# Two-layer transformer step with four attention branches and gated feed-forward blocks

A Trainium2 kernel in Tile, and a series of changes to it. Each change is traced through the code, then its result is given.

The kernel takes 512 prompt rows and 64 sample rows through two layers, each a feed-forward block, a mixing block with four attention branches, and a second feed-forward block. Most weights arrive by DMA in `raw` tiles; `wload` splits each into a `hi` and a `lo` tile of the six-slot `whl` tag, and TensorE sums three products of the split weights and activations in PSUM. `mix` keeps a long-lived pool `mix` open around two stage pools, `mix0` and `mix1`; the class `Pool` chooses between them by tag, with slot counts from `BUFS`. In the second stage `merge` takes turns among the generators `diff`, `wout` and `dsa`, so their code is interleaved at each `yield`. Tile orders accesses to each tile and hands out the slots of a tag in code order.

## The inputs

The reference program's inputs, by name, type and shape:

~~~text
x_prompt: float32 [1, 512, 1024]
x_sample: float32 [1, 64, 1024]
cache_mla: float32 [2, 1, 1024, 160]
cache_dsa: float32 [2, 1, 1024, 192]
cache_sb: float32 [2, 1, 1024, 4, 128]
cache_diff: float32 [2, 1, 1024, 4, 128]
norm_ff1: float32 [2, 1024]
w_ff1_gate: float32 [2, 1024, 2816]
w_ff1_up: float32 [2, 1024, 2816]
w_ff1_down: float32 [2, 2816, 1024]
norm_mix: float32 [2, 1024]
w_in: float32 [2, 1024, 2920]
mla_q_norm: float32 [2, 256]
mla_w_qb: float32 [2, 256, 384]
mla_kv_norm: float32 [2, 128]
mla_w_kvb: float32 [2, 128, 512]
diff_lambda: float32 [2, 4, 32]
diff_norm: float32 [2, 64]
w_out: float32 [2, 1024, 1024]
norm_ff2: float32 [2, 1024]
w_ff2_gate: float32 [2, 1024, 2816]
w_ff2_up: float32 [2, 1024, 2816]
w_ff2_down: float32 [2, 2816, 1024]
final_norm: float32 [1024]
~~~

## The kernel

This version passes the check below. Parts that the changes do not touch are left out, as marked.

~~~python
import math
from contextlib import ExitStack, contextmanager
import numpy as np
import concourse.bass as bass
import concourse.tile as tile
from concourse import mybir
from concourse.masks import make_identity
F32 = mybir.dt.float32
F32R = mybir.dt.float32r
AF = mybir.ActivationFunctionType
ALU = mybir.AluOpType
AX = mybir.AxisListType
PSUM = bass.MemoryType.PSUM
D = 1024
KC = 8
NP_, NS = 512, 64
NT = NP_ + NS
HALF = NT // 2
PAST = 1024
LS = PAST + NS
DFF = 2816
EPS = 1e-6
NEG = -1e30
SENT = -3e38
DEPTH = 2
TT = [(0, 128), (128, 128), (256, 128), (384, 128), (512, 64)]
FF_GROUPS = (range(0, 8), range(8, 16), range(16, 22))
class Builder:
    def __init__(self, tc, ctx, ins, outs):
        self.tc, self.nc, self.i, self.o = tc, tc.nc, ins, outs
        self.n = 0
        pool = lambda name, bufs, **kw: ctx.enter_context(tc.tile_pool(name=name, bufs=bufs, **kw))
# ... lines 33 to 35 left out
        self.xT = self.xp.tile([128, KC, NT], F32, tag="xT", name="xT")
        self.raw = pool("raw", 3)
        self.whl = pool("whl", 6)
        self.pQ = pool("pQ", 1, space=PSUM)
        self.pT = pool("pT", 2, space=PSUM)
        self.pO = pool("pO", 1, space=PSUM)
        self.dr = pool("dr", 1, space=bass.MemoryType.DRAM)
    def name(self, s):
        self.n += 1
        return f"{s}_{self.n}"
    def t(self, pool, shape, dt=F32, tag="t"):
        return pool.tile(shape, dt, tag=tag, name=self.name(tag))
    def psF(self):
        return self.t(self.pA, [128, 2, 512], tag="psF")
    def psA(self):
        return self.t(self.pA, [128, 512], tag="psA")
    def psT(self):
        return self.t(self.pT, [128, 512], tag="psT")
    def psQ(self):
        return self.t(self.pQ, [128, 512], tag="psQ")
    def psO(self):
        return self.t(self.pO, [128, 512], tag="psO")
    def psG(self):
        return self.t(self.pG, [128, 512], tag="psG")
    @contextmanager
    def psum(self, a, g=0):
        with ExitStack() as st:
            self.pA = st.enter_context(self.tc.tile_pool(name="pA", bufs=a, space=PSUM, reuse_waits="tile"))
            if g:
                self.pG = st.enter_context(self.tc.tile_pool(name="pG", bufs=g, space=PSUM, reuse_waits="tile"))
            yield
    def evac(self, k, out, in_):
        if k % 2:
            self.nc.scalar.copy(out, in_)
        else:
            self.nc.vector.tensor_copy(out, in_)
    def scaled(self, out, in_, scale):
        self.nc.scalar.activation(out, in_, AF.Copy, scale=scale)
    def transpose(self, out, in_):
        rows = in_.shape[0]
        self.nc.tensor.transpose(out, in_, self.ident[:rows, :rows])
    def consts(self):
        nc, cp, I = self.nc, self.cp, self.i
        C = lambda name, shape, dt=F32: cp.tile(shape, dt, tag=name, name=name)
        tmp = self.tc.tile_pool(name="tmpc", bufs=1, side="right")
        tp = tmp.__enter__()
        T = lambda name, shape: tp.tile(shape, F32, tag=name, name=name)
# ... lines 83 to 160 left out
    def load_x(self):
        nc = self.nc
        with self.tc.tile_pool(name="xin", bufs=1) as p:
            self.sq = lambda: self.t(p, [128, NT], tag="sq")
            xt = p.tile([128, 5, D], F32, tag="xt", name="xt")
# ... lines 166 to 180 left out
    def lnexp(self):
        return self.tc.keep_in_program_order(self.nc.scalar.preload_act_table_set("natural_log_exp_and_others")).ins
    def rsq(self, pool, out, ss, ninv, tag):
# ... lines 184 to 193 left out
        nc.vector.tensor_tensor(out, out, t, ALU.mult)
    def begin_norm(self, key, l):
        g0 = self.gidx[key, l] if key else None
        self.nrm = dict(g=g0, c=0)
# ... lines 198 to 214 left out
    def end_norm(self, tp=None):
# ... lines 216 to 223 left out
        self.r = r
        if tp is None:
            return
        R = self.t(tp, [128, NT], tag="R")
        p0, p1 = self.psQ(), self.psO()
        for tt, (t0, m) in enumerate(TT):
            dg = self.t(tp, [128, 128], tag="diag")
            nc.vector.tensor_scalar(dg[:m, :m], self.ident[:m, :m], r[:m, tt:tt + 1], None, ALU.mult)
            out = p1[:, 0:64] if tt == 4 else p0[:, t0:t0 + 128]
            nc.tensor.matmul(out, self.ones[:m, :], dg[:m, :m], start=True, stop=True)
        nc.scalar.copy(R[:, 0:512], p0)
        nc.scalar.copy(R[:, 512:576], p1[:, 0:64])
        self.R = R
    def wload(self, srcs, n, eng=None):
        raw = self.t(self.raw, [128, 1024], tag="raw")
        hi = self.t(self.whl, [128, 1024], F32R, tag="whl")
        lo = self.t(self.whl, [128, 1024], F32R, tag="whl")
        for view, src in srcs(raw):
            self.nc.sync.dma_start(view, src)
        self.nc.scalar.copy(hi[:, 0:n], raw[:, 0:n])
        (eng or self.nc.vector).tensor_tensor(lo[:, 0:n], raw[:, 0:n], hi[:, 0:n], ALU.subtract)
        return hi, lo
    def strip(self, w, r0, nk, c0):
        f = lambda raw: [(raw[:, 0:nk * 128].rearrange("p (c n) -> p c n", c=nk),
                          w[r0:r0 + nk * 128, c0:c0 + 128].rearrange("(c p) n -> p c n", p=128))]
        hi, lo = self.wload(f, nk * 128)
        v = lambda x: [x[:, c * 128:c * 128 + 128] for c in range(nk)]
        return v(hi), v(lo)
    def mm3(self, ps, wh, wl, ah, al):
        nc = self.nc
        n = len(wh)
        hs = [slice(0, HALF), slice(HALF, NT)]
        for c in range(n):
            for p, (w, a) in enumerate(((wh, ah), (wh, al), (wl, ah))):
                for j in range(2):
                    nc.tensor.matmul(ps[:, j, 0:HALF], w[c], a(c)[:, hs[j]], start=(c == 0 and p == 0),
                                     stop=(c == n - 1 and p == 2))
    def ff(self, l, wg, wu, wd, nxt, spill=None):
        nc, I = self.nc, self.i
        wg, wu, wd = I[wg][l], I[wu][l], I[wd][l]
        aH, aL = self.aH, self.aL
        j2 = lambda x: x.rearrange("p (j n) -> p j n", j=2)
        with (self.psum(2), self.tc.tile_pool(name="ffh", bufs=10, reuse_waits="tile") as hp,
              self.tc.tile_pool(name="fft", bufs=2, reuse_waits="tile") as tp):
            self.sq = lambda: self.t(tp, [128, NT], tag="sq")
            self.end_norm(tp)
            R2 = j2(self.R)
            for gi, grp in enumerate(FF_GROUPS):
                H = {}
                for f in grp:
                    pss = []
                    for w in (wg, wu):
                        wh, wl = self.strip(w, 0, KC, f * 128)
                        ps = self.psF()
                        self.mm3(ps, wh, wl, lambda c: aH[:, c, :], lambda c: aL[:, c, :])
                        pss.append(ps)
                    g = self.t(tp, [128, NT], tag="g")
                    u = self.t(tp, [128, NT], tag="u")
                    nc.vector.tensor_tensor(j2(g), pss[0][:, :, 0:HALF], R2, ALU.mult)
                    nc.scalar.activation(g, g, AF.Silu)
                    nc.vector.tensor_tensor(j2(u), pss[1][:, :, 0:HALF], R2, ALU.mult)
                    nc.vector.tensor_tensor(u, u, g, ALU.mult)
                    h = self.t(hp, [128, 2, NT], F32R, tag="h")
                    nc.scalar.copy(h[:, 0, :], u)
                    nc.vector.tensor_tensor(h[:, 1, :], u, h[:, 0, :], ALU.subtract)
                    H[f] = h
                last = gi == len(FF_GROUPS) - 1
                if last:
                    self.begin_norm(*nxt)
                fs = list(grp)
                for m in range(KC):
                    wh, wl = self.strip(wd, fs[0] * 128, len(fs), m * 128)
                    ps = self.psF()
                    self.mm3(ps, wh, wl, lambda c: H[fs[c]][:, 0, :], lambda c: H[fs[c]][:, 1, :])
                    xv = self.xT[:, m, :]
                    nc.vector.scalar_tensor_tensor(j2(xv), ps[:, :, 0:HALF], 0.5, j2(xv), ALU.mult, ALU.add)
                    if last:
                        self.norm_chunk(m)
                        if spill is not None:
                            nc.sync.dma_start(spill[:, m, :], xv)
    def rope(self, out1, out2, x, tt, m, nh, half, scale, pool=False):
        nc = self.nc
        tab = self.rope64 if half == 32 else self.rope32
        n = nh * 2 * half
        view = lambda t: t[:m, 0:n].rearrange("p (a d) -> p a d", d=half)
        if pool:
            xs = self.t(self.mp, [128, 256], tag="gx")
            self.scaled(view(xs), x, scale)
            x = view(xs)
        ts = []
        for k in range(2):
            t = self.t(self.mp, [128, 256], tag="rt")
            cs = tab[:m, tt, k:k + 1, :].to_broadcast([m, nh * 2, half])
            if pool:
                nc.gpsimd.tensor_tensor(view(t), x, cs, ALU.mult)
            else:
                nc.vector.scalar_tensor_tensor(view(t), x, scale, cs, ALU.mult, ALU.mult)
            ts.append(t[:m, 0:n].rearrange("p (a b d) -> p a b d", b=2, d=half))
        nc.gpsimd.tensor_tensor(out1, ts[0][:, :, 0, :], ts[1][:, :, 1, :], ALU.subtract)
        nc.gpsimd.tensor_tensor(out2, ts[0][:, :, 1, :], ts[1][:, :, 0, :], ALU.add)
    def ropeh(self, out, x, tt, m, nh, half, scale, pool=False):
        o = out.rearrange("p (a b d) -> p a b d", b=2, d=half)
        self.rope(o[:, :, 0, :], o[:, :, 1, :], x.rearrange("p (a d) -> p a d", d=half), tt, m, nh, half, scale, pool)
    def win(self, c0, n, segs=None, tts=range(5), eng=None):
        nc = self.nc
        w = self.i["w_in"][self.l]
        segs = segs or [(c0, n)]
        n = sum(s[1] for s in segs)
        per = 1024 // n
        tiles = []
        for k0 in range(0, KC, per):
            nk = min(per, KC - k0)
            def srcs(raw, k0=k0, nk=nk):
                v = raw[:, 0:nk * n].rearrange("p (c n) -> p c n", c=nk)
                o = 0
                res = []
                for s, ln in segs:
                    res.append((v[:, :, o:o + ln],
                                w[k0 * 128:(k0 + nk) * 128, s:s + ln].rearrange("(c p) n -> p c n", p=128)))
                    o += ln
                return res
            hi, lo = self.wload(srcs, nk * n, eng or nc.gpsimd)
            for c in range(nk):
                tiles.append((hi[:, c * n:c * n + n], lo[:, c * n:c * n + n]))
        for tt in tts:
            t0, m = TT[tt]
            ps = self.psG()
            for c in range(KC):
                hi, lo = tiles[c]
                a, b = self.aH[:, c, t0:t0 + m], self.aL[:, c, t0:t0 + m]
                nc.tensor.matmul(ps[:m, 0:n], a, hi, start=(c == 0), stop=False)
                nc.tensor.matmul(ps[:m, 0:n], a, lo, start=False, stop=False)
                nc.tensor.matmul(ps[:m, 0:n], b, hi, start=False, stop=(c == KC - 1))
            yield tt, m, ps[:m, 0:n], self.r[:m, tt:tt + 1]
    def op(self, dt=F32):
        return self.t(self.mp, [128, 1152], dt, tag="op")
    def big(self, dt=F32, alt=False):
        return self.t(self.mp, [128, 1152], dt, tag="Pb" if alt else "P")
    def pair(self, alt=False):
        return self.big(alt=alt)[:, 0:1024].rearrange("p (a n) -> p a n", a=2)
    def four(self, pool, tag, dt=F32):
        t = self.t(pool, [128, KC, NT], dt, tag=tag)
        v = t.rearrange("p (s c) n -> p s (c n)", c=2)
        return [v[:, s, :] for s in range(4)]
# ... lines 368 to 381 left out
    def kstack_new(self, src, m, tt, kp, ks):
        sp = self.split64(src.rearrange("p (a d) -> p a d", a=1), m, 1, True)
        ps = self.psQ()
        for j in range(2):
            self.transpose(ps[:, j * 128:j * 128 + m], sp[j][:m, 0:128].bitcast(F32))
        if tt == 4:
            for j in range(2):
                self.nc.scalar.copy(ks[j][:, PAST:LS], ps[:, j * 128:j * 128 + m])
        else:
            self.nc.scalar.copy(kp.rearrange("p (a n) -> p a n", a=2)[:, :, tt * 128:tt * 128 + 128],
                                ps[:, 0:256].rearrange("p (a n) -> p a n", a=2))
    def kstack_cache(self, raw, ks):
        for g in range(2):
            sp = self.split64(raw[:, g * 4:g * 4 + 4, :], 128, 4, True)
            for j in range(2):
                ps = self.psQ()
                for b in range(4):
                    self.transpose(ps[:, b * 128:b * 128 + 128], sp[j][:, b * 128:b * 128 + 128].bitcast(F32))
                self.evac(j, ks[j][:, g * 512:g * 512 + 512], ps)
    def kT_cache(self, src, dst):
        for g in range(2):
            ps = self.psQ()
            for b in range(4):
                self.transpose(ps[:, b * 128:b * 128 + 128], src(4 * g + b))
            self.evac(g, dst[:, g * 512:g * 512 + 512], ps)
    def q64(self, src, m, scale=1.0):
        s = self.split64(src.rearrange("p (a d) -> p a d", d=64), m, 4, False, scale)
        ps = self.psQ()
        for h in range(4):
            self.transpose(ps[:, h * m:h * m + m], s[:m, h * 128:h * 128 + 128].bitcast(F32))
        q = self.t(self.mp, [128, 512], F32R, tag="qT")
        self.nc.scalar.copy(q[:, 0:4 * m], ps[:, 0:4 * m])
        return q
    def softmax_pair(self, scores, L, mask=True, alt=False):
        nc = self.nc
        P = self.pair(alt)
# ... lines 418 to 444 left out
    def put_o(self, o, c, t0, m, src, p0=0, p1=128):
        hi, lo = (x[p0:p1, c, t0:t0 + m] for x in o)
        self.nc.scalar.copy(hi, src)
        self.nc.vector.tensor_tensor(lo, src, hi, ALU.subtract)
    def new_o(self):
        return [self.op(F32R).rearrange("p (c n) -> p c n", c=2) for _ in range(2)]
    def sample_scores(self, mms, alt=False):
        bank = self.psG if alt else self.psA
        out = [(bank(), slice(0, 512)), (bank(), slice(512, 1024)), (self.psT()[:, 0:64], slice(PAST, LS))]
        for ps, s in out:
            mms(ps, s)
        return out
    def softmax_sample(self, regs, alt=False):
        nc = self.nc
        mx = self.t(self.mp, [128, 3], tag="mx")
        for k, (ps, _) in enumerate(regs):
            nc.vector.tensor_reduce(mx[:, k:k + 1], ps, AX.X, ALU.max)
        m1 = self.t(self.mp, [128, 1], tag="m1")
        nc.vector.tensor_reduce(m1, mx, AX.X, ALU.max, negate=True)
        P = self.big(alt=alt)
        sm = self.t(self.mp, [128, 3], tag="sm")
        for k, (ps, s) in enumerate(regs):
            nc.scalar.activation(P[:, s], ps, AF.Exp, bias=m1, accum_out=sm[:, k:k + 1])
        s1 = self.t(self.mp, [128, 1], tag="s1")
        nc.vector.tensor_reduce(s1, sm, AX.X, ALU.add)
        nc.vector.reciprocal(s1, s1)
        return P, s1
    def pT_sample(self, P, alt=False):
        t = self.big(alt=alt)
        for g in range(3):
            ps = self.psT()
            nb = 4 if g < 2 else 1
            for b in range(nb):
                k0 = (g * 4 + b) * 128
                w = min(128, LS - k0)
                self.transpose(ps[:w, b * 128:b * 128 + 128], P[:, k0:k0 + w])
            if g < 2:
                self.evac(g, t[:, g * 512:g * 512 + 512], ps)
            else:
                self.evac(g, t[:64, 1024:1152], ps[:64, 0:128])
        return t.rearrange("p (b n) -> p b n", n=128)
    def av_sample(self, out, PT, Vc, Vn):
        for j in range(8):
            self.nc.tensor.matmul(out, Vc(j), PT[:, j, :], start=(j == 0), stop=False)
        self.nc.tensor.matmul(out, Vn, PT[0:64, 8, :], start=False, stop=True)
    def mix(self, l, nxt):
        nc = self.nc
        with self.psum(2, 2), self.tc.tile_pool(name="mix", bufs=1, reuse_waits="tile") as p:
            pools = [p]
            class Pool:
                def tile(_, shape, dt, tag, name):
                    q = pools[1] if tag in STAGE[self.stage] else p
                    return q.tile(shape, dt, tag=tag, name=name, bufs=BUFS.get(tag, 1))
            self.mp = Pool()
            self.l = l
            self.dq = {k: self.dr.tile([NT, w], F32, tag=f"q{k}{l}", name=f"q{k}{l}")
                       for k, w in (("a", 384), ("b", 256), ("c", 256), ("d", 256))}
            run = lambda *gens: self.merge(*gens)
            o_a, o_b, o_c, o_d = [], [], [], []
            self.stage = 0
            with self.tc.tile_pool(name="mix0", bufs=1, reuse_waits="tile") as p0:
                pools[1:] = [p0]
                self.end_norm()
                self.index()
                run(self.mla(o_a))
                self.proj_sb()
                run(self.stick(o_c))
                self.proj_diff()
                self.proj_dsa()
                sel = self.topk_prompt(), self.topk_sample()
            self.stage = 1
            with self.tc.tile_pool(name="mix1", bufs=1, reuse_waits="tile") as p1:
                pools[1:] = [p1]
                self.reload_x()
                run(self.diff(o_d), self.wout([(0, o_a), (2, o_c)]), self.dsa(o_b, sel[1]))
                self.sq = lambda: self.big()[:, 0:NT]
                self.begin_norm(*nxt)
                run(self.wout([(1, o_b), (3, o_d)], True))
    def reload_x(self):
        self.xT = self.t(self.xp, [128, KC, NT], tag="xT")
        for c in range(0, KC, 2):
            self.nc.sync.dma_start(self.xT[:, c:c + 2, :], self.xs[:, c:c + 2, :])
    def rows(self, key, tt):
        return (self.o[key + "_s"][self.l, 0] if tt == 4 else
                self.o[key + "_p"][self.l, 0, tt * 128:tt * 128 + 128])
    def index(self):
        nc, I, l = self.nc, self.i, self.l
        t = lambda shape, dt=F32, tag="t": self.t(self.mp, shape, dt, tag)
        wqb = self.op()[:, 0:768].rearrange("p (c n) -> p c n", c=2)
        wq = I["mla_w_qb"][l].rearrange("(c p) (h d) -> p c h d", p=128, d=96)
        for c in range(2):
            nc.sync.dma_start(wqb[:, c, 0:256].rearrange("p (h d) -> p h d", d=64), wq[:, c, :, 0:64])
            nc.sync.dma_start(wqb[:, c, 256:384].rearrange("p (h d) -> p h d", d=32), wq[:, c, :, 64:96])
        cqT = self.op().rearrange("p (c n) -> p c n", c=2)
        cidx = self.big()[:, 0:512].rearrange("p (b d) -> p b d", b=8)
        nc.sync.dma_start(cidx, I["cache_dsa"][l, 0][:, 128:192].rearrange("(b p) d -> p b d", p=128))
        kip = self.op(F32R)[:, 0:1024]
        kis = [self.op(F32R) for _ in range(2)]
        self.kstack_cache(cidx, kis)
        wi = t([128, 5, 8], tag="wi")
        stat = t([128, 5, 2], tag="stat")
        nc.vector.memset(stat, 1.0)
        g0 = self.gidx["mla_q_norm", l]
        for tt, m, ps, r in self.win(0, 0, [(1312, 72), (0, 256)], eng=nc.vector):
            ki = t([128, 64], tag="ki")
            self.ropeh(ki[:m], ps[:, 0:64], tt, m, 1, 32, r)
            nc.sync.dma_start(self.rows("dsa", tt)[:, 128:192], ki[:m])
            self.kstack_new(ki[:m], m, tt, kip, kis)
            nc.vector.tensor_scalar(wi[:m, tt, :], ps[:, 64:72], r, 8 ** -0.5, ALU.mult, ALU.mult)
            cq = t([128, 256], tag="gq")
            self.scaled(cq[:m], ps[:, 72:328], r)
            junk = t([128, 256], tag="gx")
            nc.scalar.activation(junk[:m], cq[:m], AF.Square, accum_out=stat[:m, tt, 0:1])
            pt = self.psQ()
            for c in range(2):
                self.transpose(pt[:, c * 128:c * 128 + m], cq[:m, c * 128:c * 128 + 128])
            for c in range(2):
                self.scaled(cqT[:, c, tt * 128:tt * 128 + m], pt[:, c * 128:c * 128 + m],
                            self.gcol[:, g0 + c:g0 + c + 1])
        mrow = self.mrow = []
        for tt, m, ps, r in self.win(256, 288, eng=nc.vector):
            mr = t([128, 160], tag="mrow")
            mrow.append(mr)
            self.scaled(mr[:m, 0:128], ps[:, 0:128], r)
            junk = t([128, 256], tag="gx")
            nc.scalar.activation(junk[:m, 0:128], mr[:m, 0:128], AF.Square, accum_out=stat[:m, tt, 1:2])
            self.ropeh(mr[:m, 128:160], ps[:, 128:160], tt, m, 1, 16, r)
            q = t([128, 256], tag="gq")
            self.ropeh(q[:m, 0:128], ps[:, 160:288], tt, m, 2, 32, r)
            nc.sync.dma_start(self.dq["b"][tt * 128:tt * 128 + m, 0:128], q[:m, 0:128])
        nc.vector.tensor_scalar(stat[:, :, 0], stat[:, :, 0], 0.5, None, ALU.mult)
        rr = self.rr = t([128, 5, 2], tag="rr")
        self.rsq(self.mp, rr, stat, 1.0 / 128, "mr")
        for tt, (t0, m) in enumerate(TT):
            pg = self.psQ()
            for c in range(2):
                nc.tensor.matmul(pg[:m, 0:384], cqT[:, c, t0:t0 + m], wqb[:, c, :], start=(c == 0), stop=(c == 1))
            q = t([128, 4, 96], tag="qm")
            rq = rr[:m, tt, 0:1]
            self.scaled(q[:m, :, 0:64], pg[:m, 0:256].rearrange("p (h d) -> p h d", d=64), rq)
            self.rope(q[:m, :, 64:80], q[:m, :, 80:96], pg[:m, 256:384].rearrange("p (a d) -> p a d", d=16), tt, m, 4,
                      16, rq)
            nc.sync.dma_start(self.dq["a"][t0:t0 + m, :], q[:m].rearrange("p h d -> p (h d)"))
        S = self.S = [None] + [t([128, 128 * (i + 1)], tag=f"S{i}") for i in range(1, 4)]
        acc = self.op()
        ws = t([128, 4], tag="ws")
        nc.vector.tensor_copy(ws[0:64], wi[0:64, 4, 0:8:2])
        nc.vector.tensor_copy(ws[64:128], wi[0:64, 4, 1:8:2])
        for hb in range(2):
            for tt, m, ps, r in self.win(800 + 256 * hb, 256, tts=range(1, 5), eng=nc.vector):
                q = t([128, 256], tag="gq")
                self.ropeh(q[:m], ps, tt, m, 4, 32, r)
                qT = self.q64(q[:m], m)
                if tt < 4:
                    L = 128 * (tt + 1)
                    for j in range(4):
                        h = hb * 4 + j
                        pa = self.psA()
                        for k in range(2):
                            nc.tensor.matmul(pa[:, 0:L], qT[:, j * 128:j * 128 + 128], kip[:, k * 512:k * 512 + L],
                                             start=(k == 0), stop=(k == 1))
                        rl = t([128, 512], tag="PT")
                        nc.scalar.activation(rl[:, 0:L], pa[:, 0:L], AF.Relu)
                        w = wi[:, tt, h:h + 1]
                        if h == 0:
                            nc.vector.tensor_scalar(S[tt], rl[:, 0:L], w, None, ALU.mult)
                        else:
                            nc.vector.scalar_tensor_tensor(S[tt], rl[:, 0:L], w, S[tt], ALU.mult, ALU.add)
                else:
                    for pr in range(2):
                        lhs = qT[:, pr * 128:pr * 128 + 128]
                        def mms(out, s):
                            for k in range(2):
                                nc.tensor.matmul(out, lhs, kis[k][:, s], start=(k == 0), stop=(k == 1))
# ... lines 619 to 628 left out
        HS = LS // 2
# ... lines 630 to 636 left out
    def topk_prompt(self):
        nc, S = self.nc, self.S
        for i in range(1, 4):
            L = 128 * (i + 1)
# ... lines 641 to 645 left out
    def topk_sample(self):
        nc, Ss = self.nc, self.Ss
        HS = LS // 2
        t = lambda shape, dt=F32, tag="t": self.t(self.mp, shape, dt, tag)
        W = t([128, HS], tag="Sw")
# ... lines 651 to 676 left out
    def proj_rows(self, cols):
        for c0, rot, dst, r in cols:
            for tt, m, ps, _ in self.win(c0, 256):
# ... lines 680 to 685 left out
                self.nc.sync.dma_start(d, q[:m] if len(d.shape) == 2 else q[:m].rearrange("p (h d) -> p h d", d=64))
    def proj_kvq(self, key, qk, k0, v0, q0, rot, rq):
        kv = lambda h: (lambda tt, m: self.rows(key, tt)[:, :, 64 * h:64 * h + 64])
        self.proj_rows([(k0, rot, kv(0), self.r), (v0, False, kv(1), self.r),
                        (q0, rot, lambda tt, m: self.dq[qk][tt * 128:tt * 128 + m, :], rq)])
    def proj_sb(self):
        self.proj_kvq("sb", "c", 1640, 1896, 1384, False, self.r)
    def proj_diff(self):
        rq = self.t(self.mp, [128, 5], tag="rq")
        self.nc.vector.tensor_scalar(rq, self.r, 32 ** -0.5, None, ALU.mult)
        self.proj_kvq("diff", "d", 2408, 2664, 2152, True, rq)
# ... lines 697 to 704 left out
    def merge(self, *gens):
        gens = list(gens)
        while gens:
            for g in list(gens):
                if next(g, self) is self:
                    gens.remove(g)
    def wout(self, parts, last=False):
# ... lines 712 to 714 left out
        for m0 in range(0, KC, 2):
            ops = []
            for g, o in parts:
                r0 = 2 * g * 128
                def srcs(raw):
                    return [(raw[:, 0:512].rearrange("p (c n) -> p c n", c=2),
                             w[r0:r0 + 256, m0 * 128:m0 * 128 + 256].rearrange("(c p) n -> p c n", p=128))]
# ... lines 722 to 740 left out
    def mla(self, o):
# ... lines 742 to 798 left out
        for tt, (t0, m) in enumerate(TT):
# ... lines 800 to 807 left out
            if tt < 4:
                L = t0 + 128
                for pr in range(2):
                    def scores(j, out):
                        h = 2 * pr + j
                        nc.tensor.matmul(out, qT[:96, h * 128:h * 128 + 128], kT[pr][:96, j * 512:j * 512 + L],
                                         start=True, stop=True)
                    P, rs = self.softmax_pair(scores, L)
                    PT = []
# ... lines 817 to 823 left out
            else:
# ... lines 825 to 831 left out
                for pr in range(2):
                    lq, lr = ql[:, pr * 128:pr * 128 + 128], qT[64:96, pr * 128:pr * 128 + 128]
                    def mms(out, s):
                        nc.tensor.matmul(out, lq, lats[:, s], start=True, stop=False)
                        nc.tensor.matmul(out, lr, krs[64:96, s], start=False, stop=True)
                    P, rs = self.softmax_sample(self.sample_scores(mms))
                    nc.vector.tensor_scalar(P[:, 0:LS], P[:, 0:LS], rs, None, ALU.mult)
                    PT = self.pT_sample(P)
# ... lines 840 to 844 left out
                for h in range(4):
                    nc.tensor.matmul(po[64 * (h % 2):64 * (h % 2) + 64, (h // 2) * 64:(h // 2) * 64 + 64],
                                     wkv[:, 1, h * 64:h * 64 + 64], ol[:, h * 64:h * 64 + 64], start=True, stop=True)
                for pr in range(2):
                    self.put_o(o, pr, 512, 64, po[:, pr * 64:pr * 64 + 64])
    def load_half(self, key, dst, h):
        for b in range(4):
            self.nc.sync.dma_start(dst[:, b * 256:b * 256 + 256].rearrange("p (h d) -> p h d", d=64),
                                   self.o[key + "_p"][self.l, 0, b * 128:b * 128 + 128, :, 64 * h:64 * h + 64])
    def load_new(self, key, dst, h):
        self.nc.sync.dma_start(dst.rearrange("p (h d) -> p h d", d=64),
                               self.o[key + "_s"][self.l, 0, :, :, 64 * h:64 * h + 64])
    def load_cache(self, key, pr, h, dst):
        src = self.i["cache_" + key][self.l, 0].rearrange("(b p) h d -> p b h d", p=128)
        for j in range(2):
            self.nc.sync.dma_start(dst[:, 0:1024].rearrange("p (b h d) -> p b h d", h=2, d=64)[:, :, j, :],
                                   src[:, :, 2 * pr + j, 64 * h:64 * h + 64])
        return dst
    def load_q(self, key, tt, m):
        q = self.t(self.mp, [128, 384], tag="q")
        self.nc.sync.dma_start(q[:m, 0:256], self.dq[key][tt * 128:tt * 128 + m, :])
        return q[:, 0:256]
    def kT_sample(self, key, pr, ksn, kT):
        kc = self.load_cache(key, pr, 0, self.t(self.raw, [128, 1024], tag="raw"))
        self.kT_cache(lambda b: kc[:, b * 128:b * 128 + 128], kT)
        ps = self.psQ()
        self.transpose(ps[:, 0:64], ksn[:, pr * 128:pr * 128 + 128])
        self.nc.scalar.copy(kT[:, PAST:LS], ps[:, 0:64])
        return kT
    def stick(self, o):
        nc = self.nc
        t = lambda shape, dt=F32, tag="t": self.t(self.mp, shape, dt, tag)
        kT, vn, kTs, vc = self.four(self.xp, "xT")
        kn = self.t(self.raw, [128, 1024], tag="raw")
        ksn, vsn = t([64, 256], tag="ksn"), t([64, 256], tag="vsn")
        self.load_half("sb", kn, 0)
        self.load_half("sb", vn, 1)
        self.load_new("sb", ksn, 0)
        self.load_new("sb", vsn, 1)
        kT3 = kT[:, 0:1024].rearrange("p (a n) -> p a n", a=2)
        for tt in range(4):
            pt = self.psQ()
            for pr in range(2):
                self.transpose(pt[:, pr * 128:pr * 128 + 128], kn[:, tt * 256 + pr * 128:tt * 256 + pr * 128 + 128])
            self.evac(tt, kT3[:, :, tt * 128:tt * 128 + 128], pt[:, 0:256].rearrange("p (a n) -> p a n", a=2))
        o += self.new_o()
        def qT(tt, m):
            q = self.load_q("c", tt, m)
            pt = self.psQ()
            for pr in range(2):
                self.transpose(pt[:, pr * 128:pr * 128 + m], q[:m, pr * 128:pr * 128 + 128])
            return pt[:, 0:256]
        def sample(pr):
            kTs, vc = sreg[pr]
            self.kT_sample("sb", pr, ksn, kTs)
            self.load_cache("sb", pr, 1, vc)
            def mms(out, s):
                new = s.start == PAST
                nc.tensor.matmul(out, self.qbds[:, pr, :], kTs[:, s], start=True, stop=not new)
                if new:
                    nc.tensor.matmul(out, self.identR, self.triS, start=False, stop=True)
# ... lines 906 to 909 left out
            PT = self.pT_sample(a)
# ... lines 911 to 918 left out
        for tt, (t0, m) in enumerate(TT[:4]):
            yield
            L = t0 + 128
            q = t([128, 256], tag="qc")
            nc.scalar.copy(q, qT(tt, m))
            for pr in range(2):
# ... lines 925 to 933 left out
                PT = [self.pT_prompt(a[:, j, :], tt, j) for j in range(2)]
# ... lines 935 to 951 left out
    def stack32(self, src, m, order):
        nc = self.nc
        s = self.t(self.mp, [128, 512], F32R, tag="qs")
        v = s[:m].rearrange("p (a b d) -> p a b d", b=4, d=32)
        x = src.rearrange("p (a o d) -> p a o d", o=1, d=32).to_broadcast([m, 4, 2, 32])
        nc.scalar.copy(v[:, :, order[0], :], x)
        nc.vector.tensor_tensor(v[:, :, order[1], :], x, v[:, :, order[0], :], ALU.subtract)
        return s
    def diff(self, o):
        nc, l = self.nc, self.l
        t = lambda shape, dt=F32, tag="t": self.t(self.mp, shape, dt, tag)
        kS = self.four(self.actp, "aH", F32R)
        vn = self.op()
        kn = self.t(self.raw, [128, 1024], tag="raw")
        ksn, vsn = t([64, 256], tag="ksn"), t([64, 256], tag="vsn")
        self.load_half("diff", kn, 0)
        self.load_half("diff", vn, 1)
        self.load_new("diff", ksn, 0)
        self.load_new("diff", vsn, 1)
        lam = self.lam[:, l:l + 1]
# ... lines 972 to 977 left out
        for tt in range(4):
            for g in range(2):
                pt = stacks(kn[:, tt * 256 + g * 128:tt * 256 + g * 128 + 128], 128, (slice(0, 2), slice(2, 4)))
                for h in range(2):
                    dst = kS[2 * g + h][:, 0:1024].rearrange("p (a n) -> p a n", a=2)
                    self.evac(h, dst[:, :, tt * 128:tt * 128 + 128],
                              pt[:, h * 256:h * 256 + 256].rearrange("p (a n) -> p a n", a=2))
        OF = self.op().rearrange("p (c n) -> p c n", c=2)
        def combine(P0, P1, r0, r1, L):
            lr = t([128, 1], tag="lr")
            nc.vector.tensor_tensor(lr, r1, lam, ALU.mult)
            self.scaled(P1, P1, lr)
            nc.vector.scalar_tensor_tensor(P0, P0, r0, P1, ALU.mult, ALU.subtract)
        def sample(pr):
# ... lines 992 to 995 left out
            for mp in range(2):
                def mms(out, s):
                    nc.tensor.matmul(out, self.qbdd[:, pr, mp, :], kTs[:, s], start=True, stop=True)
                Ps.append(self.softmax_sample(self.sample_scores(mms)))
            combine(Ps[0][0][:, 0:LS], Ps[1][0][:, 0:LS], Ps[0][1], Ps[1][1], LS)
            PT = self.pT_sample(Ps[0][0])
# ... lines 1002 to 1014 left out
        for tt, (t0, m) in enumerate(TT[:4]):
            yield
            q = self.load_q("d", tt, m)
            L = t0 + 128
            for g in range(2):
# ... lines 1020 to 1022 left out
                PT = []
                for h in range(2):
                    def scores(b, out):
                        nc.tensor.matmul(out, qT[:, (2 * h + b) * 128:(2 * h + b) * 128 + 128],
                                         kS[2 * g + h][:, b * 512:b * 512 + L], start=True, stop=True)
# ... lines 1028 to 1038 left out
        for c0, c1 in ((0, 512), (512, 576)):
# ... lines 1040 to 1056 left out
            nc.vector.scalar_tensor_tensor(v(y), of, self.dncol[l], v(y), ALU.mult, ALU.mult)
            nc.scalar.copy(o[0][:, :, c0:c1], v(y))
            nc.vector.tensor_tensor(o[1][:, :, c0:c1], v(y), o[0][:, :, c0:c1], ALU.subtract)
            yield
    def dsa(self, o, sel):
        nc, I, O, l = self.nc, self.i, self.o, self.l
        t = lambda shape, dt=F32, tag="t": self.t(self.mp, shape, dt, tag)
        S = self.S
# ... lines 1065 to 1069 left out
        ck, cv = ckv[:, :, 0:64], ckv[:, :, 64:128]
        kv = t([128, 4, 128], tag="kv")
        nc.sync.dma_start(kv, O["dsa_p"][l, 0][:, 0:128].rearrange("(b p) d -> p b d", p=128))
        kvs = t([64, 128], tag="kvs")
        nc.sync.dma_start(kvs[:, 0:128], O["dsa_s"][l, 0][:, 0:128])
        o += self.new_o()
        self.kstack_cache(ck, ks)
        for tt, (t0, m) in enumerate(TT):
            self.kstack_new(kvs[:, 0:64] if tt == 4 else kv[:, tt, 0:64], m, tt, kp, ks)
        for tt, (t0, m) in enumerate(TT):
            yield
            q = self.load_q("b", tt, m)
            qT = self.q64(q[:m], m, 0.125)
            if tt < 4:
                L = t0 + 128
                if tt:
                    bias = t([128, 512], F32R, tag="qs")[:, 0:L]
                    nc.vector.tensor_scalar(bias, S[tt], SENT, NEG, ALU.not_equal, ALU.mult)
                for pr in range(2):
                    def scores(j, out):
                        lhs = qT[:, (2 * pr + j) * 128:(2 * pr + j) * 128 + 128]
                        nc.tensor.matmul(out, lhs, kp[:, 0:L], start=True, stop=False)
                        nc.tensor.matmul(out, lhs, kp[:, 512:512 + L], start=False, stop=(tt == 0))
                        if tt:
                            nc.tensor.matmul(out, self.identR, bias, start=False, stop=True)
                    P, rs = self.softmax_pair(scores, L, tt == 0, True)
                    PT = []
                    for j in range(2):
                        nc.vector.tensor_scalar(P[:, j, 0:L], P[:, j, 0:L], rs[:, j:j + 1], None, ALU.mult)
                        PT.append(self.pT_prompt(P[:, j, :], tt, j))
                    po = self.av_prompt(PT, lambda kt, j: kv[:, kt, 64:128], tt)
                    self.put_o(o, pr, t0, 128, po[:, 0:128])
                    yield
            else:
                HS = LS // 2
                bias = self.big(F32R, True)[:, 0:HS]
                nc.vector.tensor_scalar(bias, sel, 0.5, NEG, ALU.is_lt, ALU.mult)
                for pr in range(2):
                    lhs = qT[:, pr * 128:pr * 128 + 128]
                    def mms(out, s):
                        for k in range(2):
                            nc.tensor.matmul(out, lhs, ks[k][:, s], start=(k == 0), stop=False)
                        if s.start == 512:
                            nc.tensor.matmul(out[:, 0:32], self.dupl[0], bias[:, 512:544], start=False, stop=False)
                            nc.tensor.matmul(out[:, 32:512], self.dupl[1], bias[:, 0:480], start=False, stop=True)
                        else:
                            h = 0 if s.start == 0 else 1
                            nc.tensor.matmul(out, self.dupl[h], bias[:, s.start - h * HS:s.stop - h * HS], start=False,
                                             stop=True)
                    P, rs = self.softmax_sample(self.sample_scores(mms, True), True)
                    nc.vector.tensor_scalar(P[:, 0:LS], P[:, 0:LS], rs, None, ALU.mult)
                    PT = self.pT_sample(P, True)
                    po = self.psO()
                    self.av_sample(po[0:64, 0:128], PT, lambda j: cv[:, j, :], kvs[:, 64:128])
                    for j in range(2):
                        hi, lo = (x[64 * j:64 * j + 64, pr, 512:576] for x in o)
                        nc.scalar.copy(hi, po[0:64, 64 * j:64 * j + 64])
                        nc.vector.tensor_tensor(lo, po[0:64, 64 * j:64 * j + 64], hi, ALU.subtract)
                    yield
    def final(self):
        nc = self.nc
        self.end_norm()
        with self.tc.tile_pool(name="fin", bufs=2) as p:
            g = p.tile([128, D], F32, tag="fg", name="fg", bufs=1)
            nc.sync.dma_start(g, self.i["final_norm"].rearrange("(o d) -> o d", o=1).to_broadcast([128, D]))
            for tt, (t0, m) in enumerate(TT):
                y = p.tile([128, D], F32, tag="y", name=f"y{tt}")
                for hb in range(2):
                    ps = self.psT()
                    for c in range(4):
                        self.transpose(ps[:m, c * 128:c * 128 + 128], self.xT[:, hb * 4 + c, t0:t0 + m])
                    nc.vector.scalar_tensor_tensor(y[:m, hb * 512:hb * 512 + 512], ps[:m], self.r[:m, tt:tt + 1],
                                                   g[:m, hb * 512:hb * 512 + 512], ALU.mult, ALU.mult)
                dst = self.o["y_s"][0] if tt == 4 else self.o["y_p"][0, t0:t0 + m, :]
                nc.sync.dma_start(dst, y[:m])
    def run(self):
        self.consts()
        self.load_x()
        for l in range(DEPTH):
            self.xs = self.dr.tile([128, KC, NT], F32, tag=f"xs{l}", name=f"xs{l}")
            self.ff(l, "w_ff1_gate", "w_ff1_up", "w_ff1_down", ("norm_mix", l), self.xs)
            self.mix(l, ("norm_ff2", l))
            self.ff(l, "w_ff2_gate", "w_ff2_up", "w_ff2_down", ("norm_ff1", l + 1) if l + 1 < DEPTH else (None, 0))
        self.final()
STAGE = ({'wkv', 'mrow', 'gq', 'gx', 'rt', 'qm', 'ql', 'crow1', 'ki'}, {'Pb', 'kvs', 'kv'})
BUFS = dict(Pb=3, op=6, P=4, mrow=5, gq=3, gx=2, rt=4, qs=3, qT=2, PT=3, q=3, qm=1, mx=8, sm=6, rs=6, m1=3, s1=4, lr=4,
            ki=1, ql=2, m8=4)
_INS = ['x_prompt', 'x_sample', 'cache_mla', 'cache_dsa', 'cache_sb', 'cache_diff', 'norm_ff1', 'w_ff1_gate',
        'w_ff1_up', 'w_ff1_down', 'norm_mix', 'w_in', 'mla_q_norm', 'mla_w_qb', 'mla_kv_norm', 'mla_w_kvb',
        'diff_lambda', 'diff_norm', 'w_out', 'norm_ff2', 'w_ff2_gate', 'w_ff2_up', 'w_ff2_down', 'final_norm']
_OUTS = [("y_p", (1, NP_, D)), ("y_s", (1, NS, D)),
         ("mla_p", (DEPTH, 1, NP_, 160)), ("dsa_p", (DEPTH, 1, NP_, 192)),
# ... lines 1162 to 1164 left out
def _rope_table(d):
# ... lines 1166 to 1169 left out
    pos[4, :NS] = PAST + np.arange(NS, dtype=np.float32)
    ang = pos[:, :, None] * freqs
    tab = np.stack([np.cos(ang), np.sin(ang)], axis=2).astype(np.float32)
    return np.ascontiguousarray(tab.transpose(1, 0, 2, 3))
def kernel(**inputs):
# ... lines 1175 to 1178 left out
    for name in _INS:
        a = np.ascontiguousarray(inputs[name])
        arrays["in_" + name] = a
        ins[name] = nc.dram_tensor("in_" + name, a.shape, F32, kind="ExternalInput").ap()
    for name, d in (("rope64", 64), ("rope32", 32)):
        a = _rope_table(d)
        arrays["in_" + name] = a
        ins[name] = nc.dram_tensor("in_" + name, a.shape, F32, kind="ExternalInput").ap()
    for name, shape in _OUTS:
        outs[name] = nc.dram_tensor("out_" + name, shape, F32, kind="ExternalOutput").ap()
# ... lines 1189 to 1193 left out
~~~

## The check

Each version is built for the chip and then run in the instruction-level simulator with its race detector on. The run must end, and the outputs must be finite and agree with the reference within bounds. A version can fail by a data race (a PSUM bank conflict among them), a semaphore race, a deadlock, NaN or inf, wrong values, a read of memory that it has not written, or a refusal by the build. The simulator fills memory that was never written with NaN and refuses most reads of bytes that still belong to an earlier tile. Tile gives a tile its slot at its first write; tiles of one tag take their slots in the order in which the code first writes them, while other ready work may be reordered; a deadlock over slots is found when the kernel is built.

## Change 1, to the kernel above

This one passes the check and is taken as given; some later changes start from it.

~~~diff
--- before.py
+++ after.py
@@ -324,7 +324,7 @@
     def ropeh(self, out, x, tt, m, nh, half, scale, pool=False):
         o = out.rearrange("p (a b d) -> p a b d", b=2, d=half)
         self.rope(o[:, :, 0, :], o[:, :, 1, :], x.rearrange("p (a d) -> p a d", d=half), tt, m, nh, half, scale, pool)
-    def win(self, c0, n, segs=None, tts=range(5), eng=None):
+    def win(self, c0, n, segs=None, tts=range(5)):
         nc = self.nc
         w = self.i["w_in"][self.l]
         segs = segs or [(c0, n)]
@@ -342,7 +342,7 @@
                                 w[k0 * 128:(k0 + nk) * 128, s:s + ln].rearrange("(c p) n -> p c n", p=128)))
                     o += ln
                 return res
-            hi, lo = self.wload(srcs, nk * n, eng or nc.gpsimd)
+            hi, lo = self.wload(srcs, nk * n, nc.gpsimd)
             for c in range(nk):
                 tiles.append((hi[:, c * n:c * n + n], lo[:, c * n:c * n + n]))
         for tt in tts:
@@ -530,7 +530,7 @@
     def index(self):
         nc, I, l = self.nc, self.i, self.l
         t = lambda shape, dt=F32, tag="t": self.t(self.mp, shape, dt, tag)
-        wqb = self.op()[:, 0:768].rearrange("p (c n) -> p c n", c=2)
+        wqb = t([128, 2, 384], tag="wq")
         wq = I["mla_w_qb"][l].rearrange("(c p) (h d) -> p c h d", p=128, d=96)
         for c in range(2):
             nc.sync.dma_start(wqb[:, c, 0:256].rearrange("p (h d) -> p h d", d=64), wq[:, c, :, 0:64])
@@ -545,7 +545,7 @@
         stat = t([128, 5, 2], tag="stat")
         nc.vector.memset(stat, 1.0)
         g0 = self.gidx["mla_q_norm", l]
-        for tt, m, ps, r in self.win(0, 0, [(1312, 72), (0, 256)], eng=nc.vector):
+        for tt, m, ps, r in self.win(0, 0, [(1312, 72), (0, 256)]):
             ki = t([128, 64], tag="ki")
             self.ropeh(ki[:m], ps[:, 0:64], tt, m, 1, 32, r)
             nc.sync.dma_start(self.rows("dsa", tt)[:, 128:192], ki[:m])
@@ -562,7 +562,7 @@
                 self.scaled(cqT[:, c, tt * 128:tt * 128 + m], pt[:, c * 128:c * 128 + m],
                             self.gcol[:, g0 + c:g0 + c + 1])
         mrow = self.mrow = []
-        for tt, m, ps, r in self.win(256, 288, eng=nc.vector):
+        for tt, m, ps, r in self.win(256, 288):
             mr = t([128, 160], tag="mrow")
             mrow.append(mr)
             self.scaled(mr[:m, 0:128], ps[:, 0:128], r)
@@ -591,7 +591,7 @@
         nc.vector.tensor_copy(ws[0:64], wi[0:64, 4, 0:8:2])
         nc.vector.tensor_copy(ws[64:128], wi[0:64, 4, 1:8:2])
         for hb in range(2):
-            for tt, m, ps, r in self.win(800 + 256 * hb, 256, tts=range(1, 5), eng=nc.vector):
+            for tt, m, ps, r in self.win(800 + 256 * hb, 256, tts=range(1, 5)):
                 q = t([128, 256], tag="gq")
                 self.ropeh(q[:m], ps, tt, m, 4, 32, r)
                 qT = self.q64(q[:m], m)
@@ -1151,8 +1151,8 @@
             self.mix(l, ("norm_ff2", l))
             self.ff(l, "w_ff2_gate", "w_ff2_up", "w_ff2_down", ("norm_ff1", l + 1) if l + 1 < DEPTH else (None, 0))
         self.final()
-STAGE = ({'wkv', 'mrow', 'gq', 'gx', 'rt', 'qm', 'ql', 'crow1', 'ki'}, {'Pb', 'kvs', 'kv'})
-BUFS = dict(Pb=3, op=6, P=4, mrow=5, gq=3, gx=2, rt=4, qs=3, qT=2, PT=3, q=3, qm=1, mx=8, sm=6, rs=6, m1=3, s1=4, lr=4,
+STAGE = ({'wq', 'wkv', 'mrow', 'gq', 'gx', 'rt', 'qm', 'ql', 'crow1', 'ki'}, {'Pb', 'kvs', 'kv'})
+BUFS = dict(Pb=3, op=6, P=4, mrow=5, gq=3, gx=2, rt=4, qs=4, qT=2, PT=3, q=3, qm=1, mx=8, sm=6, rs=6, m1=3, s1=4, lr=4,
             ki=1, ql=2, m8=4)
 _INS = ['x_prompt', 'x_sample', 'cache_mla', 'cache_dsa', 'cache_sb', 'cache_diff', 'norm_ff1', 'w_ff1_gate',
         'w_ff1_up', 'w_ff1_down', 'norm_mix', 'w_in', 'mla_q_norm', 'mla_w_qb', 'mla_kv_norm', 'mla_w_kvb',
~~~

## Change 2, on top of change 1

~~~diff
--- before.py
+++ after.py
@@ -1152,7 +1152,7 @@
             self.ff(l, "w_ff2_gate", "w_ff2_up", "w_ff2_down", ("norm_ff1", l + 1) if l + 1 < DEPTH else (None, 0))
         self.final()
 STAGE = ({'wq', 'wkv', 'mrow', 'gq', 'gx', 'rt', 'qm', 'ql', 'crow1', 'ki'}, {'Pb', 'kvs', 'kv'})
-BUFS = dict(Pb=3, op=6, P=4, mrow=5, gq=3, gx=2, rt=4, qs=4, qT=2, PT=3, q=3, qm=1, mx=8, sm=6, rs=6, m1=3, s1=4, lr=4,
+BUFS = dict(Pb=3, op=6, P=4, mrow=5, gq=3, gx=2, rt=4, qs=3, qT=2, PT=4, q=3, qm=1, mx=8, sm=6, rs=6, m1=3, s1=4, lr=4,
             ki=1, ql=2, m8=4)
 _INS = ['x_prompt', 'x_sample', 'cache_mla', 'cache_dsa', 'cache_sb', 'cache_diff', 'norm_ff1', 'w_ff1_gate',
         'w_ff1_up', 'w_ff1_down', 'norm_mix', 'w_in', 'mla_q_norm', 'mla_w_qb', 'mla_kv_norm', 'mla_w_kvb',
~~~

The change takes one slot from the `qs` tag, leaving three, and gives one to the `PT` tag, making four. Two things are to be checked: whether three `qs` slots cover every `qs` tile that is live at once in the merged generators, and whether the `mix` pool with four `PT` slots fits in SBUF in both stages.

The printed `qs` tiles are `s` in `stack32` and `bias` in `dsa`. `bias` stays open across one `yield`, between `pr` 0 and `pr` 1; its last reader is the `identR` matmul of `pr` 1, so `dsa` carries one at a time. The split tiles in `q64`, `kstack_new` and `kstack_cache` are read out by transposes inside the same call, with no `yield` between. The kernel as printed at the top lists `qs=3` for these same writes, reads and yields. The version this change starts from differs there only in the subtraction's engine and the tag of `wqb`, and neither opens a `qs` tile nor moves a last read. Three slots cover them.

Neither `qs` nor `PT` is in a `STAGE` set, so both tags live in `p`, the `mix` pool. The printed tiles of both are `[128, 512]` of four bytes, 2048 bytes per partition. `mix` gives up 2048 bytes and takes 2048, while `mix0` and `mix1` keep their sizes. The total in each stage is that of the starting version, which fits.

Verdict: it passes the check.

Result: the version passed the check.

## Change 3, on top of change 1

~~~diff
--- before.py
+++ after.py
@@ -542,10 +542,11 @@
         kis = [self.op(F32R) for _ in range(2)]
         self.kstack_cache(cidx, kis)
         wi = t([128, 5, 8], tag="wi")
+        mrow = self.mrow = []
         stat = t([128, 5, 2], tag="stat")
         nc.vector.memset(stat, 1.0)
         g0 = self.gidx["mla_q_norm", l]
-        for tt, m, ps, r in self.win(0, 0, [(1312, 72), (0, 256)]):
+        for tt, m, ps, r in self.win(0, 0, [(1312, 72), (384, 32), (0, 256)]):
             ki = t([128, 64], tag="ki")
             self.ropeh(ki[:m], ps[:, 0:64], tt, m, 1, 32, r)
             nc.sync.dma_start(self.rows("dsa", tt)[:, 128:192], ki[:m])
~~~

The change adds the 32 columns from 384 to the first `win` call in `index` and creates the `mrow` list earlier. Two things are to be checked: whether `ps[:, 72:328]` holds the 256 columns that `cq` needs, and whether the `hi` and `lo` tiles that `win` keeps at the new width fit in the six `whl` slots.

In `srcs` the offset `o` grows by `ln` in list order, so `ps` columns 0:72 come from 1312, 72:104 from 384 and 104:360 from 0. `ps[:, 72:328]` therefore holds 32 rope columns and only 224 of the 256 that `cq` needs. Those would be wrong values, but values exist only in a run, and the slots are settled at the build.

At this width `per = 1024 // n` is 1024 // 360 = 2. `k0` takes 0, 2, 4 and 6, so four `wload` calls open eight `whl` tiles for six slots. The seventh, first written by `self.nc.scalar.copy(hi[:, 0:n], raw[:, 0:n])`, waits for one of the first six.

Every `tt` reads all of `tiles`, so those six stay open until the matmuls of `tt` 4. `tt` 0 and `tt` 1 take both `psG` slots, and each needs chunks 6 and 7, which the fourth load supplies, to finish. `tt` 2 gets no `psG` slot and `tt` 4 is never reached. The seventh tile waits on readers that wait on it.

Verdict: it deadlocks.

Result: the version deadlocked.

~~~text
DeadlockException: Deadlock detected!
Tile whl_411_4345 (needed by I-4350, InstTensorCopy from kernel.py::243) is waiting for a slot of tag 'whl' of pool 'whl' (bufs=6); all of that tag's slots are held by whl_402_4321, whl_403_4322, whl_405_4329, whl_406_4330, whl_408_4337, whl_409_4338.
Tile ssum_2045_13566 (needed by I-13567, InstMemset from kernel.py::199) is waiting for a slot of tag 'ssum' of pool 'act' (bufs=1); all of that tag's slots are held by ssum_1677_9688.
Tile raw_469_4620 (needed by I-4623, InstDMACopy from kernel.py::242) is waiting for a slot of tag 'raw' of pool 'raw' (bufs=3); all of that tag's slots are held by raw_410_4344, raw_463_4608, raw_466_4614.
[cut]
~~~

## Change 4, on top of change 1

~~~diff
--- before.py
+++ after.py
@@ -1152,7 +1152,7 @@
             self.ff(l, "w_ff2_gate", "w_ff2_up", "w_ff2_down", ("norm_ff1", l + 1) if l + 1 < DEPTH else (None, 0))
         self.final()
 STAGE = ({'wq', 'wkv', 'mrow', 'gq', 'gx', 'rt', 'qm', 'ql', 'crow1', 'ki'}, {'Pb', 'kvs', 'kv'})
-BUFS = dict(Pb=3, op=6, P=4, mrow=5, gq=3, gx=2, rt=4, qs=4, qT=2, PT=3, q=3, qm=1, mx=8, sm=6, rs=6, m1=3, s1=4, lr=4,
+BUFS = dict(Pb=3, op=6, P=4, mrow=5, gq=4, gx=2, rt=4, qs=3, qT=2, PT=3, q=3, qm=1, mx=8, sm=6, rs=6, m1=3, s1=4, lr=4,
             ki=1, ql=2, m8=4)
 _INS = ['x_prompt', 'x_sample', 'cache_mla', 'cache_dsa', 'cache_sb', 'cache_diff', 'norm_ff1', 'w_ff1_gate',
         'w_ff1_up', 'w_ff1_down', 'norm_mix', 'w_in', 'mla_q_norm', 'mla_w_qb', 'mla_kv_norm', 'mla_w_kvb',
~~~

The change gives the first-stage tag `gq` a fourth slot and returns `qs` from four slots to three. Two things are to be checked: whether the `mix0` pool with the larger `gq` fits in SBUF beside the other pools, and whether three `qs` slots cover every `qs` tile that must be held at once in both stages.

`gq` is in `STAGE[0]`, so during the first stage its slots belong to `mix0`. Its printed tiles, `cq` and `q` in `index`, are `[128, 256]` fp32, 1024 bytes per partition, and `gq=4` adds one such slot. `qs` is in no `STAGE` set and lives in `mix`, which stays open around `mix0`. Its printed tiles are `[128, 512]` of four bytes, so `qs=3` frees 2048 bytes. Stage 0 needs 1024 bytes less than in the version it starts from. In stage 1 `mix` is 2048 bytes smaller and the tags of `mix1` are unchanged. Both fit.

In `index` the split tiles are read by transposes within `kstack_cache`, `kstack_new` or `q64`, before the call returns. In stage 1 `bias` of `dsa` is held over the `yield` between `pr` 0 and `pr` 1, and ends with the `scores` of `pr` 1. The kernel printed at the top gives these lines `qs=3`; the starting version changed the subtraction's engine and the tag of `wqb`, which leaves the order of `qs` writes, reads and yields intact. Three slots hold them in both stages.

Verdict: it passes the check.

Result: the version passed the check.

## Change 5, to the kernel above

~~~diff
--- before.py
+++ after.py
@@ -542,17 +542,21 @@
         kis = [self.op(F32R) for _ in range(2)]
         self.kstack_cache(cidx, kis)
         wi = t([128, 5, 8], tag="wi")
+        mrow = self.mrow = []
         stat = t([128, 5, 2], tag="stat")
         nc.vector.memset(stat, 1.0)
         g0 = self.gidx["mla_q_norm", l]
-        for tt, m, ps, r in self.win(0, 0, [(1312, 72), (0, 256)], eng=nc.vector):
+        for tt, m, ps, r in self.win(0, 0, [(1312, 72), (384, 32), (0, 256)], eng=nc.vector):
             ki = t([128, 64], tag="ki")
             self.ropeh(ki[:m], ps[:, 0:64], tt, m, 1, 32, r)
             nc.sync.dma_start(self.rows("dsa", tt)[:, 128:192], ki[:m])
             self.kstack_new(ki[:m], m, tt, kip, kis)
             nc.vector.tensor_scalar(wi[:m, tt, :], ps[:, 64:72], r, 8 ** -0.5, ALU.mult, ALU.mult)
+            mr = t([128, 160], tag="mrow")
+            mrow.append(mr)
+            self.ropeh(mr[:m, 128:160], ps[:, 72:104], tt, m, 1, 16, r)
             cq = t([128, 256], tag="gq")
-            self.scaled(cq[:m], ps[:, 72:328], r)
+            self.scaled(cq[:m], ps[:, 104:360], r)
             junk = t([128, 256], tag="gx")
             nc.scalar.activation(junk[:m], cq[:m], AF.Square, accum_out=stat[:m, tt, 0:1])
             pt = self.psQ()
@@ -561,16 +565,13 @@
             for c in range(2):
                 self.scaled(cqT[:, c, tt * 128:tt * 128 + m], pt[:, c * 128:c * 128 + m],
                             self.gcol[:, g0 + c:g0 + c + 1])
-        mrow = self.mrow = []
-        for tt, m, ps, r in self.win(256, 288, eng=nc.vector):
-            mr = t([128, 160], tag="mrow")
-            mrow.append(mr)
+        for tt, m, ps, r in self.win(0, 0, [(256, 128), (416, 128)], eng=nc.vector):
+            mr = mrow[tt]
             self.scaled(mr[:m, 0:128], ps[:, 0:128], r)
             junk = t([128, 256], tag="gx")
             nc.scalar.activation(junk[:m, 0:128], mr[:m, 0:128], AF.Square, accum_out=stat[:m, tt, 1:2])
-            self.ropeh(mr[:m, 128:160], ps[:, 128:160], tt, m, 1, 16, r)
             q = t([128, 256], tag="gq")
-            self.ropeh(q[:m, 0:128], ps[:, 160:288], tt, m, 2, 32, r)
+            self.ropeh(q[:m, 0:128], ps[:, 128:256], tt, m, 2, 32, r)
             nc.sync.dma_start(self.dq["b"][tt * 128:tt * 128 + m, 0:128], q[:m, 0:128])
         nc.vector.tensor_scalar(stat[:, :, 0], stat[:, :, 0], 0.5, None, ALU.mult)
         rr = self.rr = t([128, 5, 2], tag="rr")
~~~

The change moves the 32 rope columns of `mrow` from the second `win` call in `index` to the first, so the calls become 360 and 256 columns wide. Two things are to be checked: whether each `ps` slice matches the new segment order, and whether all `hi` and `lo` tiles that `win` holds through its `tts` loop fit in the six `whl` slots.

The offset `o` in `srcs` grows by `ln`. The first call fills `ps` columns 0:72 from 1312, 72:104 from 384 and 104:360 from 0, which `ps[:, 72:104]` and `ps[:, 104:360]` match. The second fills 0:128 from 256 and 128:256 from 416, which its two reads match. Both widths are under the 512 fp32 columns that the Trainium skill's page "PSUM — Partial Sum Buffer" allows one matmul.

For the first call `per = 1024 // n` gives 1024 // 360 = 2, so `wload` runs four times and opens eight `whl` tiles. Three pairs fill the six slots. The fourth `hi`, written by `self.nc.scalar.copy(hi[:, 0:n], raw[:, 0:n])`, waits for a release.

Each `tt` reads every entry of `tiles`, so the held pairs end only with `tt` 4. `tt` 0 and `tt` 1 occupy the two `psG` slots and cannot finish without chunks 6 and 7, the fourth load. `tt` 2 finds no `psG` slot, `tt` 4 never runs, and no `whl` slot is released.

Verdict: it deadlocks.

Result: the version deadlocked.

~~~text
DeadlockException: Deadlock detected!
Tile whl_411_4345 (needed by I-4350, InstTensorCopy from kernel.py::243) is waiting for a slot of tag 'whl' of pool 'whl' (bufs=6); all of that tag's slots are held by whl_402_4321, whl_403_4322, whl_405_4329, whl_406_4330, whl_408_4337, whl_409_4338.
Tile ssum_2042_13562 (needed by I-13563, InstMemset from kernel.py::199) is waiting for a slot of tag 'ssum' of pool 'act' (bufs=1); all of that tag's slots are held by ssum_1674_9684.
Tile psG_439_4468 (needed by I-4469, InstMatmult from kernel.py::354) is waiting for a slot of tag 'psG' of pool 'pG' (bufs=2); all of that tag's slots are held by psG_413_4352, psG_426_4410.
[cut]
~~~

## Change 6, on top of change 1

~~~diff
--- before.py
+++ after.py
@@ -1152,7 +1152,7 @@
             self.ff(l, "w_ff2_gate", "w_ff2_up", "w_ff2_down", ("norm_ff1", l + 1) if l + 1 < DEPTH else (None, 0))
         self.final()
 STAGE = ({'wq', 'wkv', 'mrow', 'gq', 'gx', 'rt', 'qm', 'ql', 'crow1', 'ki'}, {'Pb', 'kvs', 'kv'})
-BUFS = dict(Pb=3, op=6, P=4, mrow=5, gq=3, gx=2, rt=4, qs=4, qT=2, PT=3, q=3, qm=1, mx=8, sm=6, rs=6, m1=3, s1=4, lr=4,
+BUFS = dict(Pb=3, op=6, P=4, mrow=5, gq=3, gx=2, rt=6, qs=3, qT=2, PT=3, q=3, qm=1, mx=8, sm=6, rs=6, m1=3, s1=4, lr=4,
             ki=1, ql=2, m8=4)
 _INS = ['x_prompt', 'x_sample', 'cache_mla', 'cache_dsa', 'cache_sb', 'cache_diff', 'norm_ff1', 'w_ff1_gate',
         'w_ff1_up', 'w_ff1_down', 'norm_mix', 'w_in', 'mla_q_norm', 'mla_w_qb', 'mla_kv_norm', 'mla_w_kvb',
~~~

The change raises the first-stage tag `rt` from four slots to six and returns `qs` from four to three. Two things are to be checked: whether the `mix0` pool with six `rt` slots fits in SBUF beside the other pools, and whether three `qs` slots cover every `qs` tile that must be held at once in both stages.

Each `rope` call opens two `rt` tiles, `t = self.t(self.mp, [128, 256], tag="rt")`, of 1024 bytes per partition. `rt` is in `STAGE[0]`, so `rt=6` adds 2 × 1024 = 2048 bytes to `mix0`. `qs` is taken from `p`, the `mix` pool that encloses `mix0`, and its printed tiles are `[128, 512]` of four bytes; giving up one slot frees 2048 bytes. The sum of the two pools in stage 0 does not grow over the version it starts from, which fits. In stage 1 `mix` is smaller and the tag set of `mix1` is the same.

A `qs` slot is held from a tile's first write to its last read. Within `q64`, `kstack_new` and `kstack_cache` the transposes read the split tiles before the call ends. `bias` in `dsa` spans the `yield` after `pr` 0 and is last read by the `scores` of `pr` 1, one at a time. The printed kernel serves exactly this sequence with `qs=3`, and the starting version's edits, an engine argument and the tag of `wqb`, add no tile to it. Three slots suffice.

Verdict: it passes the check.

Result: the version passed the check.

## Change 7, to the kernel above

This one passes the check and is taken as given; later changes start from it.

~~~diff
--- before.py
+++ after.py
@@ -23,6 +23,7 @@
 NEG = -1e30
 SENT = -3e38
 DEPTH = 2
+WT = 1080
 TT = [(0, 128), (128, 128), (256, 128), (384, 128), (512, 64)]
 FF_GROUPS = (range(0, 8), range(8, 16), range(16, 22))
 class Builder:
@@ -235,9 +236,9 @@
         nc.scalar.copy(R[:, 512:576], p1[:, 0:64])
         self.R = R
     def wload(self, srcs, n, eng=None):
-        raw = self.t(self.raw, [128, 1024], tag="raw")
-        hi = self.t(self.whl, [128, 1024], F32R, tag="whl")
-        lo = self.t(self.whl, [128, 1024], F32R, tag="whl")
+        raw = self.t(self.raw, [128, WT], tag="raw")
+        hi = self.t(self.whl, [128, WT], F32R, tag="whl")
+        lo = self.t(self.whl, [128, WT], F32R, tag="whl")
         for view, src in srcs(raw):
             self.nc.sync.dma_start(view, src)
         self.nc.scalar.copy(hi[:, 0:n], raw[:, 0:n])
@@ -329,7 +330,7 @@
         w = self.i["w_in"][self.l]
         segs = segs or [(c0, n)]
         n = sum(s[1] for s in segs)
-        per = 1024 // n
+        per = WT // n
         tiles = []
         for k0 in range(0, KC, per):
             nk = min(per, KC - k0)
@@ -542,17 +543,21 @@
         kis = [self.op(F32R) for _ in range(2)]
         self.kstack_cache(cidx, kis)
         wi = t([128, 5, 8], tag="wi")
+        mrow = self.mrow = []
         stat = t([128, 5, 2], tag="stat")
         nc.vector.memset(stat, 1.0)
         g0 = self.gidx["mla_q_norm", l]
-        for tt, m, ps, r in self.win(0, 0, [(1312, 72), (0, 256)], eng=nc.vector):
+        for tt, m, ps, r in self.win(0, 0, [(1312, 72), (384, 32), (0, 256)], eng=nc.vector):
             ki = t([128, 64], tag="ki")
             self.ropeh(ki[:m], ps[:, 0:64], tt, m, 1, 32, r)
             nc.sync.dma_start(self.rows("dsa", tt)[:, 128:192], ki[:m])
             self.kstack_new(ki[:m], m, tt, kip, kis)
             nc.vector.tensor_scalar(wi[:m, tt, :], ps[:, 64:72], r, 8 ** -0.5, ALU.mult, ALU.mult)
+            mr = t([128, 160], tag="mrow")
+            mrow.append(mr)
+            self.ropeh(mr[:m, 128:160], ps[:, 72:104], tt, m, 1, 16, r)
             cq = t([128, 256], tag="gq")
-            self.scaled(cq[:m], ps[:, 72:328], r)
+            self.scaled(cq[:m], ps[:, 104:360], r)
             junk = t([128, 256], tag="gx")
             nc.scalar.activation(junk[:m], cq[:m], AF.Square, accum_out=stat[:m, tt, 0:1])
             pt = self.psQ()
@@ -561,16 +566,13 @@
             for c in range(2):
                 self.scaled(cqT[:, c, tt * 128:tt * 128 + m], pt[:, c * 128:c * 128 + m],
                             self.gcol[:, g0 + c:g0 + c + 1])
-        mrow = self.mrow = []
-        for tt, m, ps, r in self.win(256, 288, eng=nc.vector):
-            mr = t([128, 160], tag="mrow")
-            mrow.append(mr)
+        for tt, m, ps, r in self.win(0, 0, [(256, 128), (416, 128)], eng=nc.vector):
+            mr = mrow[tt]
             self.scaled(mr[:m, 0:128], ps[:, 0:128], r)
             junk = t([128, 256], tag="gx")
             nc.scalar.activation(junk[:m, 0:128], mr[:m, 0:128], AF.Square, accum_out=stat[:m, tt, 1:2])
-            self.ropeh(mr[:m, 128:160], ps[:, 128:160], tt, m, 1, 16, r)
             q = t([128, 256], tag="gq")
-            self.ropeh(q[:m, 0:128], ps[:, 160:288], tt, m, 2, 32, r)
+            self.ropeh(q[:m, 0:128], ps[:, 128:256], tt, m, 2, 32, r)
             nc.sync.dma_start(self.dq["b"][tt * 128:tt * 128 + m, 0:128], q[:m, 0:128])
         nc.vector.tensor_scalar(stat[:, :, 0], stat[:, :, 0], 0.5, None, ALU.mult)
         rr = self.rr = t([128, 5, 2], tag="rr")
@@ -865,7 +867,7 @@
         self.nc.sync.dma_start(q[:m, 0:256], self.dq[key][tt * 128:tt * 128 + m, :])
         return q[:, 0:256]
     def kT_sample(self, key, pr, ksn, kT):
-        kc = self.load_cache(key, pr, 0, self.t(self.raw, [128, 1024], tag="raw"))
+        kc = self.load_cache(key, pr, 0, self.t(self.raw, [128, WT], tag="raw"))
         self.kT_cache(lambda b: kc[:, b * 128:b * 128 + 128], kT)
         ps = self.psQ()
         self.transpose(ps[:, 0:64], ksn[:, pr * 128:pr * 128 + 128])
@@ -962,7 +964,7 @@
         t = lambda shape, dt=F32, tag="t": self.t(self.mp, shape, dt, tag)
         kS = self.four(self.actp, "aH", F32R)
         vn = self.op()
-        kn = self.t(self.raw, [128, 1024], tag="raw")
+        kn = self.t(self.raw, [128, WT], tag="raw")
         ksn, vsn = t([64, 256], tag="ksn"), t([64, 256], tag="vsn")
         self.load_half("diff", kn, 0)
         self.load_half("diff", vn, 1)
~~~

## Change 8, on top of change 7

~~~diff
--- before.py
+++ after.py
@@ -330,7 +330,7 @@
         w = self.i["w_in"][self.l]
         segs = segs or [(c0, n)]
         n = sum(s[1] for s in segs)
-        per = WT // n
+        per = 1024 // n
         tiles = []
         for k0 in range(0, KC, per):
             nk = min(per, KC - k0)
@@ -877,7 +877,7 @@
         nc = self.nc
         t = lambda shape, dt=F32, tag="t": self.t(self.mp, shape, dt, tag)
         kT, vn, kTs, vc = self.four(self.xp, "xT")
-        kn = self.t(self.raw, [128, 1024], tag="raw")
+        kn = self.t(self.raw, [128, WT], tag="raw")
         ksn, vsn = t([64, 256], tag="ksn"), t([64, 256], tag="vsn")
         self.load_half("sb", kn, 0)
         self.load_half("sb", vn, 1)
~~~

The change computes `per` in `win` from 1024 again instead of `WT`, and allocates `kn` in `stick` at width `WT`. Two things are to be checked: whether `load_half` and the transposes in `stick` touch only written columns of the wider `kn`, and whether the `hi` and `lo` tiles of the 360-column `win` call fit together in the six `whl` slots.

`load_half` writes `dst[:, b * 256:b * 256 + 256]` for `b` from 0 to 3, columns 0 to 1023 of `kn`. The transposes in `stick` read 128 columns from `tt * 256 + pr * 128`, ending at column 1023 for `tt` 3 and `pr` 1. Columns 1024 to 1079 are neither written nor read, and the `raw` tag already has `WT` wide tiles from `wload`, so its slots do not grow.

The first `win` call in `index` has segments of 72, 32 and 256 columns, n = 360. `per = 1024 // n` is now 2 where 1080 // 360 was 3. Loads go from three to four, and `whl` tiles from six to eight, against six slots. The fourth `hi` cannot be written by `self.nc.scalar.copy(hi[:, 0:n], raw[:, 0:n])` until a slot of the earlier pairs is released.

Those pairs are read in every `tt`, the last time in `tt` 4. `tt` 0 and `tt` 1 hold both `psG` slots and need chunks 6 and 7 from that fourth load. `tt` 2 to `tt` 4 get no `psG` slot, so no pair is released and the circle is closed.

Verdict: it deadlocks.

Result: the version deadlocked.

~~~text
DeadlockException: Deadlock detected!
Tile whl_411_4345 (needed by I-4350, InstTensorCopy from kernel.py::244) is waiting for a slot of tag 'whl' of pool 'whl' (bufs=6); all of that tag's slots are held by whl_402_4321, whl_403_4322, whl_405_4329, whl_406_4330, whl_408_4337, whl_409_4338.
Tile ssum_2042_13562 (needed by I-13563, InstMemset from kernel.py::200) is waiting for a slot of tag 'ssum' of pool 'act' (bufs=1); all of that tag's slots are held by ssum_1674_9684.
Tile psG_439_4468 (needed by I-4469, InstMatmult from kernel.py::355) is waiting for a slot of tag 'psG' of pool 'pG' (bufs=2); all of that tag's slots are held by psG_413_4352, psG_426_4410.
[cut]
~~~
